# A change to a kernel

A Trainium2 kernel in raw Bass. Each change is traced through the code before it is run; then its result is given, and at the end why.

## The inputs

From the reference program:

~~~python
D_MODEL = 1024
BATCH = 1
SEQ = 256
DEPTH = 1
PLE_DIM = 256
D_POOL = 512
POOL_WINDOWS = (2, 4, 8, 16)
N_POOL_GROUPS = len(POOL_WINDOWS)
POOL_GROUP = D_POOL // N_POOL_GROUPS
D_ATTN = D_MODEL - D_POOL
N_HEADS = 8
HEAD_DIM = D_ATTN // N_HEADS
MOBA_BLOCK = 256
MOBA_TOPK = 3
Q_CHUNK = 32
NUM_BUCKETS = 32
MAX_DISTANCE = 128
D_FF = 2816
CONV_WIDTH = 3
EPS = 1e-6
D_IN = D_POOL + 3 * D_ATTN
DEPTH_2 = 2
N_MEM = 256
N_MIXERS = 3
HEAD_DIM_2 = 64
MIX_HEADS = 12
MIX_WIDTH = MIX_HEADS * HEAD_DIM_2
XA_HEADS = 4
XA_WIDTH = XA_HEADS * HEAD_DIM_2
OUT_IN = MIX_WIDTH + XA_WIDTH
ROPE_THETA = 500000.0
ROT_DIM = HEAD_DIM_2 // 4
LN_EPS = 1e-5
RMS_EPS = 1e-6
DEEPNORM_ALPHA = (2.0 * DEPTH_2) ** 0.25
DEEPNORM_BETA = (8.0 * DEPTH_2) ** -0.25
NSA_KV_HEADS = 4
NSA_GROUP = MIX_HEADS // NSA_KV_HEADS
NSA_KV_WIDTH = NSA_KV_HEADS * HEAD_DIM_2
CMP_LEN = 32
CMP_STRIDE = 16
CMP_HIDDEN = 128
SEL_BLOCK = 64
SEL_TOPK = 16
WINDOW = 512
NSA_QBLOCK = 32
MLA_Q_RANK = 256
def setup_inputs(seed=0):
    out = dict(first_inputs(seed))
    for name, value in second_inputs(seed + 1).items():
        if name != "x":
            out[name + "_2"] = value
    return out
def setup_inputs(seed=0):
    import zlib
    import numpy as np
    out = dict(_drawn_inputs(seed))
    spreads = {}
    factors = {'conv_b': 3.584,
     'nsa_cmp_pe_2': 6.227,
     'mla_q_norm_2': 8.0,
     'mla_kv_norm_2': 8.0,
     'moe_b_grp_2': 6.314,
     'moe_b_exp_2': 8.0}
    for name, (base, spread) in spreads.items():
        noise = np.random.default_rng([zlib.crc32(name.encode()), seed]).standard_normal(out[name].shape)
        drawn = base * np.exp(spread * noise) if base else spread * noise
        out[name] = __import__('jax').numpy.asarray(drawn.astype(out[name].dtype))
    for name, factor in factors.items():
        out[name] = (out[name] * factor).astype(out[name].dtype)
    return out
~~~

## The kernel

This version passes the check below. Parts that the changes do not touch are left out, as marked.

~~~python
from contextlib import ExitStack
import numpy as np
import concourse.bass as bass
from concourse import mybir
F32 = mybir.dt.float32
F32R = mybir.dt.float32r
I32 = mybir.dt.int32
ALU = mybir.AluOpType
ACT = mybir.ActivationFunctionType
AX = mybir.AxisListType
T, D = 256, 1024
KC = 8
# ... lines 13 to 16 left out
CAP = 64
NCMP = 15
TWO_PI_INV = float(np.float32(1.0 / (2.0 * np.pi)))
MAGIC = float(1.5 * 2.0 ** 23)
def two_pi_parts():
    parts, rest = [], 2.0 * np.pi
    for _ in range(4):
        m, e = np.frexp(rest)
        p = np.ldexp(np.floor(m * 512.0) / 512.0, e)
        parts.append(float(p))
        rest -= p
    return parts
def constants():
    ident = np.eye(128, dtype=np.float32)
# ... lines 31 to 55 left out
    row = np.broadcast_to(row, (128, row.size))
    return np.ascontiguousarray(np.concatenate(
        [ident, causal, np.ascontiguousarray(cok).reshape(128, 30), row, ident[::-1],
         (p < np.arange(128)[None, :]).astype(np.float32), np.ones((128, 128), np.float32),
         np.broadcast_to(np.arange(CAP, dtype=np.float32) - 1000.0, (128, CAP)),
         np.concatenate([np.eye(CAP)] * 2)], axis=1), np.float32), onehot
C_ID, C_MASK, C_COK, C_INV, C_CNT, C_RANK, C_FLIP, C_UP, C_ONE, C_IOTA = 0, 128, 384, 414, 438, 502, 506, 634, 762, 890
C_TWO = C_IOTA + CAP
C_ALL = C_TWO + CAP
class Queue:
# ... lines 66 to 68 left out
    def wait(self, *toks):
        for tok in toks:
            if tok is None:
                continue
            if isinstance(tok, list):
                self.wait(*tok)
                continue
            sem, n = tok
            if self.seen.get(sem.name, 0) < n:
                self.seen[sem.name] = n
                self.ops.append(("wait", sem, n))
    def do(self, fn, *toks, inc=True):
        self.wait(*toks)
        if self.serial and self.count:
            self.wait((self.sem, self.count))
        if not inc:
            self.ops.append(("op", fn, None, 0))
            return None
        self.count += 1
        self.ops.append(("op", fn, self.sem, 1))
        return (self.sem, self.count)
    def dma(self, fn, sem, *toks):
        self.wait(*toks)
        self.ops.append(("op", fn, sem, 16))
    def emit(self, eng, ops=None):
        for op in self.ops if ops is None else ops:
            if op[0] == "wait":
# ... lines 96 to 102 stand in the diff
            elif op[0] == "level":
                eng.drain()
                eng.sem_inc(self.sem, op[1])
            else:
                ins = op[1](eng)
                if op[2] is not None:
                    ins.then_inc(op[2], op[3])
class Place:
    made = []
    def __init__(self, ap):
        self.ap, self.free = ap, []
        Place.made.append(self)
class Slot:
    def __init__(self, ap, sems):
        self.ap, self.halves = ap, [Place(ap[:, 0:2048]), Place(ap[:, 2048:4096])]
# ... lines 118 to 122 left out
    free = property(None, give)
class Ring:
    def __init__(self, places):
        self.places, self.at = places, 0
    def take(self):
        p = self.places[self.at % len(self.places)]
        self.at += 1
        return p
def build(nc, ins, out, const, onehot, scratch):
    ctx = ExitStack()
    Place.made.clear()
    with ctx:
# ... lines 135 to 138 left out
        PE, V, S, G, SP = (Queue(sem(n)) for n in ("s_pe", "s_dve", "s_act", "s_pool", "s_sp"))
        G.serial = V.serial = S.serial = True
        banks = [Place(ctx.enter_context(nc.psum_tensor(f"ps{i}", [128, 512], F32))) for i in range(8)]
        work = Ring(banks[0:4])
# ... lines 143 to 145 left out
        for i in range(NSLOT):
            if i == NSLOT - 2:
                with ExitStack() as same:
                    cuts = Ring([Place([same.enter_context(nc.sbuf_tensor(f"{n}{j}", [128, 1024], F32R))
                                        for n in ("phi", "plo")]) for j in range(4)])
            slots.append(Slot(sb(f"w{i}", [128, 4096]), (sem(f"s_wa{i}"), sem(f"s_wb{i}"))))
        wring, mring = Ring(slots[:NSLOT - 2]), Ring(slots)
# ... lines 153 to 156 left out
        def fork(count, tok, short, long):
            queues = (PE, V, S, G, SP)
# ... lines 159 to 161 left out
            rings = (wring, mring, cuts, work, Lb, Pb, Tb)
            at = [r.at for r in rings]
            free = [list(p.free) for p in Place.made]
            n0, pre = [h.n for p in slots for h in p.halves], list(ahead)
            ends = []
            for path in (short, long):
                for q, (c, seen, _) in zip(queues, start):
# ... lines 169 to 171 left out
                for p, f in zip(Place.made, free):
# ... lines 173 to 181 left out
            for k, q in enumerate(queues):
                two = [e[0][k] for e in ends]
                q.count = max(c for c, _, _ in two) + 1
                if q is SP:
                    q.count -= 1
                else:
                    for c, _, ops in two:
# ... lines 189 to 192 left out
            for p in Place.made:
                p.free = list(join)
            return join
        def stream(*parts, halves=False):
            if ahead:
                return ahead.pop(0)
            sl = (mring if halves else wring).take()
            toks = []
            for h, (dst, src) in zip(sl.halves, parts):
                SP.dma(lambda e, d=dst(sl.ap), s=src: e.dma_start(d, s), h.sem,
# ... lines 203 to 215 left out
        hT = sb("hT", [128, KC, T])
# ... lines 217 to 239 left out
        ident = cst[:, C_ID:C_ID + 128]
# ... lines 241 to 248 left out
        def ar(n):
            a = arena[:, ar_at[0]:ar_at[0] + n]
            ar_at[0] += n
            assert ar_at[0] <= 12360
            return a
# ... lines 254 to 311 left out
        def gain(i, row, after=None):
            g = gains[i]
            G.dma(lambda e, a=g.ap, r=row: e.dma_start(a[:, :], r.partition_broadcast(128)), g.sem, g.free, after)
# ... lines 315 to 327 left out
        def evac(dst, src, tok, scale=None, eng=None):
            if eng is None:
                flip[0] ^= 1
                eng = "S" if flip[0] else "V"
            if eng == "S":
                if scale is None:
                    return S.do(lambda e: e.copy(dst, src), tok)
                return S.do(lambda e: e.mul(dst, src, scale), tok)
            if scale is None:
                return V.do(lambda e: e.tensor_copy(dst, src), tok)
            return V.do(lambda e: e.tensor_scalar(dst, src, scale, None, ALU.mult), tok)
        def evac2(dst, src, tok, scale=None):
# ... lines 340 to 412 left out
        def turn_row(t, src, dst, tok, eng=None):
# ... lines 414 to 468 left out
        def out_proj(pair, ltok, use, row):
# ... lines 470 to 473 left out
            for t in range(2):
                for j, (pc, k) in enumerate(pcs):
                    PE.wait(k)
                    for q in range(2):
                        d = three(bks[t].ap[:, :], [a[:, 2 * j + q, t * 128:t * 128 + 128] for a in pair],
                                  [a[:, q * 512:q * 512 + 512] for a in pc.ap], j == 0 and q == 0, j == 3 and q == 1,
                                  inc=q == 1)
# ... lines 481 to 523 left out
        def attention(jobs, ready, pair_out):
            n = len(jobs)
            for i in range(n + 3):
# ... lines 527 to 568 left out
                if 2 <= i <= n + 1:
# ... lines 570 to 573 left out
                    for o, (q, s) in enumerate(todo):
                        d = PE.do(lambda e, o=o, q=q, s=s, b=bk.ap, P=j["P"].ap: e.transpose(
                            b[:, o * 128:o * 128 + 128], P[:, q * 256 + s * 128:q * 256 + s * 128 + 128], ident),
                            inc=(o == len(todo) - 1))
# ... lines 578 to 582 left out
                if i >= 3:
# ... lines 584 to 591 left out
                    for o, (l, r) in enumerate(mm):
                        d = PE.do(lambda e, o=o, l=l, r=r, b=ob.ap, hp=hp, t=t, n=len(mm): e.matmul(
                            b[hp:hp + 64, t * 128:t * 128 + 128], l, r, start=(o == 0), stop=(o == n - 1)),
                            inc=(o == len(mm) - 1))
# ... lines 596 to 641 left out
        bk = work.take()
# ... lines 643 to 645 left out
        bk.free = [T_col]
# ... lines 647 to 654 left out
        for k in range(3):
            a1 = V.do(lambda e, k=k: e.tensor_scalar(ang[:, k, :], inv, posf[:, k:k + 1], None, ALU.mult), a0, T_cst)
# ... lines 657 to 671 left out
        def rope(x1, x2, k, lo, hi, heads, tmp, tok, p=128):
            n = hi - lo
            c, s = trig[0:p, 0, k, lo:hi], trig[0:p, 1, k, lo:hi]
            for _ in heads:
                c, s = c.unsqueeze(1), s.unsqueeze(1)
            c, s = c.broadcast_to([p, *heads, n]), s.broadcast_to([p, *heads, n])
            V.wait(tok, T_trig)
            V.do(lambda e: e.tensor_tensor(tmp[0], x1, c, ALU.mult))
            V.do(lambda e: e.tensor_tensor(tmp[1], x2, s, ALU.mult))
            V.do(lambda e: e.tensor_tensor(tmp[2], x1, s, ALU.mult))
            a = V.do(lambda e: e.tensor_tensor(tmp[3], x2, c, ALU.mult))
            V.do(lambda e: e.tensor_tensor(x1, tmp[0], tmp[1], ALU.subtract), a)
            return V.do(lambda e: e.tensor_tensor(x2, tmp[2], tmp[3], ALU.add))
        a = G.do(lambda e: e.memset(relx[32:33, :], 1.0))
        bk = work.take()
# ... lines 687 to 689 left out
        bk.free = [k]
# ... lines 691 to 697 left out
        bk = work.take()
        d = PE.do(lambda e, b=bk.ap: e.transpose(b[:, 0:32], pes[0:32, :], ident[0:32, 0:32]), bk.free)
        T_peT = V.do(lambda e, b=bk.ap: e.tensor_copy(peT, b[:, 0:32]), d)
        bk.free = [T_peT]
# ... lines 702 to 709 left out
        def keep(dst, key, scale=None):
# ... lines 711 to 746 left out
        for g in range(4):
            src, tok = uT[:, g, :], toks["u"]
            for s in range(g + 1):
                sh = 1 << s
                dst = (pA, pB)[s % 2]
# ... lines 752 to 820 left out
            def take(c, b, d, u=u, two=two):
                two.append((b, d, []))
                if c == 1:
                    conv(u, two)
                return two[c][2]
            feat3((hTr, yTr), T_h2, 512, lambda c, h: h * 256 + c * 128, take)
        bk = work.take()
# ... lines 828 to 832 left out
        bk.free = [T_pT]
# ... lines 834 to 854 left out
        for pc, _ in pcs:
# ... lines 856 to 870 left out
        sl.free = [d]
# ... lines 872 to 897 left out
        def turn_cols(src, c0, chunks, dst, tok, scale=None, step=128, eng=None):
            res = []
            for c in range(0, chunks, 2):
                bk = work.take()
                PE.wait(bk.free, tok)
                m = min(2, chunks - c)
                for q in range(2 * m):
                    cc, t = c + q // 2, q % 2
                    a = src[:, t, c0 + cc * step:c0 + cc * step + 128]
                    d = PE.do(lambda e, b=bk.ap, q=q, a=a: e.transpose(b[:, q * 128:q * 128 + 128], a, ident),
                              inc=(q == 2 * m - 1))
                k = evac(dst[:, c:c + m, :], bk.ap[:, 0:m * 256].rearrange("p (c t) -> p c t", c=m), d, scale, eng)
# ... lines 910 to 921 left out
        r2 = [sm(2) for _ in range(5)]
        pick = sm(32).rearrange("p (t g j) -> p t g j", t=2, g=4)
        gate = sm(32).rearrange("p (t n) -> p t n", t=2)
        rank = cst[:, C_RANK:C_RANK + 4].unsqueeze(1).broadcast_to([128, 2, 4])
        def bc(a, n=4):
            return a.unsqueeze(2).broadcast_to([128, 2, n])
        def first_max(dst, src, mx, tok):
# ... lines 929 to 932 left out
            return V.do(lambda e: e.tensor_tensor(dst, c4, bc(r2[4]), ALU.is_equal), a)
# ... lines 934 to 936 left out
        def moe(i, tok, after):
# ... lines 938 to 941 left out
            def unit(kind, ex):
                w = ins[{"g": "moe_w_gate_2", "u": "moe_w_up_2", "d": "moe_w_down_2"}[kind]][i, ex]
# ... lines 944 to 953 left out
            def weights(kind, ex):
                assert todo.pop(0) == (kind, ex)
                sl, wt = stream(*unit(kind, ex), halves=True)
                return sl, wt, wview(sl, 4, 1024) if kind == "d" else wview(sl, KC, 512)
            parts, dn, cut = [], {}, [0]
            def split(eng=V):
# ... lines 960 to 962 left out
                kind, j = "gu"[r // 4], r % 4
                cut[0] += 1
                if j == 0:
                    if kind == "u" and ex:
                        dn[ex - 1] = weights("d", ex - 1)
                    now[:] = weights(kind, ex)
                sl, wt, wv = now
# ... lines 970 to 973 left out
                a = S.do(lambda e: e.copy(hi[:, :, :], src), wt, pc.free)
                k = eng.do(lambda e: e.tensor_tensor(lo[:, :, :], src, hi[:, :, :].bitcast(F32), ALU.subtract), a, wt)
                if j % 2:
                    sl.halves[j // 2].free = [k]
                parts.append((pc, k))
            now = []
            lgT = Lb.take()
            for t in range(2):
                T_xT = turn_row(t, x, hT, tok[t], "SV"[t])
                bk = work.take()
                PE.wait(bk.free, T_xT, T_small)
                for k in range(KC):
                    d = PE.do(lambda e, b=bk.ap, t=t, k=k: e.matmul(
                        b[0:20, 0:128], wge[:, i, k, :], hT[:, k, t * 128:t * 128 + 128],
                        start=(k == 0), stop=(k == KC - 1)), inc=(k == KC - 1))
                kl = S.do(lambda e, b=bk.ap, t=t: e.copy(lgT.ap[0:20, t * 128:t * 128 + 128], b[0:20, 0:128]), d, lgT.free)
                bk.free = [kl]
            for _ in range(4):
                split(G)
            gate0 = tuple(now)
            bk = work.take()
            PE.wait(bk.free, kl)
            for t in range(2):
                d = PE.do(lambda e, b=bk.ap, t=t: e.transpose(
                    b[:, t * 20:t * 20 + 20], lgT.ap[0:20, t * 128:t * 128 + 128], ident[0:20, 0:20]), inc=(t == 1))
            lgT.free = [d]
            a = V.do(lambda e, b=bk.ap: e.tensor_tensor(
                lg, b[:, 0:40].rearrange("p (t n) -> p t n", t=2),
                bge[:, i, :].unsqueeze(1).broadcast_to([128, 2, 20]), ALU.add), d)
            bk.free = [a]
            gmax, gs, m1, m2 = r2[0], r2[1], r2[2], r2[3]
            a = first_max(ohg, lg[:, :, 0:4], gmax, a)
            a = V.do(lambda e: e.tensor_tensor(
                pick, lg[:, :, 4:20].rearrange("p t (g j) -> p t g j", g=4),
                ohg.unsqueeze(3).broadcast_to([128, 2, 4, 4]), ALU.mult), a)
# ... lines 1009 to 1013 left out
            sel = V.do(lambda e: e.tensor_tensor(
                pick, ohg.unsqueeze(3).broadcast_to([128, 2, 4, 4]), oh1.unsqueeze(2).broadcast_to([128, 2, 4, 4]),
                ALU.mult), a)
            def gates():
# ... lines 1018 to 1027 left out
                return V.do(lambda e: e.tensor_tensor(
                    gate.rearrange("p t (g j) -> p t g j", g=4), ohg.unsqueeze(3).broadcast_to([128, 2, 4, 4]),
                    w4.unsqueeze(2).broadcast_to([128, 2, 4, 4]), ALU.mult))
            bk = work.take()
            up, one = cst[:, C_UP:C_UP + 128], cst[:, C_ONE:C_ONE + 128]
            PE.wait(bk.free, sel)
            for col, rows_, l, t, first, last in ((0, 128, up, 0, True, True), (16, 128, one, 0, True, False),
                                                  (16, 128, up, 1, False, True), (32, 1, one[:, 0:1], 0, True, False),
                                                  (32, 1, one[:, 0:1], 1, False, True)):
                d = PE.do(lambda e, b=bk.ap, c=col, r=rows_, l=l, t=t, f=first, z_=last: e.matmul(
                    b[0:r, c:c + 16], l, pick[:, t, :, :].rearrange("p g j -> p (g j)"), start=f, stop=z_), inc=last)
# ... lines 1039 to 1044 left out
            def short():
                todo[:] = order[1:]
                ur, yb = Ring(banks[0:2]), banks[2:4]
                P4 = hT[:, :, :].rearrange("p c t -> p (c t)").rearrange("p (t e s) -> p t e s", t=2, e=16)
                Pg4 = z[:, :, :].rearrange("p t (e s) -> p t e s", e=16)
                kP = []
                def places(e0, e1):
                    n = e1 - e0
                    for t in range(2):
                        io = cst[:, C_IOTA:C_IOTA + CAP].unsqueeze(1).broadcast_to([128, n, CAP])
                        pt = pos[:, t * 16 + e0:t * 16 + e1].unsqueeze(2).broadcast_to([128, n, CAP])
# ... lines 1056 to 1059 left out
                def gather(p, hf):
# ... lines 1061 to 1065 left out
                    for c in range(4):
                        for t in range(2):
                            d = PE.do(lambda e, b=bk.ap, c=c, t=t, kc=4 * hf + c: e.matmul(
                                b[:, c * 128:c * 128 + 128], x[:, t, kc * 128:kc * 128 + 128],
                                P4[:, t, 2 * p:2 * p + 2, :].rearrange("p e s -> p (e s)"),
                                start=(t == 0), stop=(t == 1)), inc=(c == 3 and t == 1))
                    def keep():
                        v = xg.ap.rearrange("p (e k h s) -> p h k e s", e=2, k=KC, h=2)
                        b4 = bk.ap[:, :].rearrange("p (c e s) -> p c e s", c=4, e=2)
                        part = [[v[:, h, 4 * hf:4 * hf + 4, ee, :] for h in range(2)] for ee in range(2)]
                        for ee, (hi, lo) in enumerate(part):
                            k = S.do(lambda e, hi=hi, ee=ee: e.copy(hi, b4[:, :, ee, :]), d, xg.free)
                        V.wait(k)
                        for ee, (hi, lo) in enumerate(part):
                            k = V.do(lambda e, hi=hi, lo=lo, ee=ee: e.tensor_tensor(
                                lo, b4[:, :, ee, :], hi.bitcast(F32), ALU.subtract))
# ... lines 1082 to 1084 left out
                def way_back(p):
                    bk, bt = ur.take(), bts.take()
                    PE.wait(bk.free, kG)
                    for t in range(2):
                        d = PE.do(lambda e, b=bk.ap, t=t: e.transpose(
                            b[:, t * 128:t * 128 + 128], Pg4[:, t, 2 * p:2 * p + 2, :].rearrange("p e s -> p (e s)"),
                            ident), inc=(t == 1))
# ... lines 1092 to 1140 left out
                for ex in range(16):
# ... lines 1142 to 1144 left out
                    for gv in range(2):
                        bk = ur.take()
                        PE.wait(bk.free)
                        for j in range(4):
                            pc, kp = parts.pop(0)
                            PE.wait(kp, kx[j // 2])
                            for q in range(2):
                                c0 = (ex % 2) * 1024 + (2 * j + q) * 128
                                for w in pc.ap:
                                    d = PE.do(lambda e, b=bk.ap, xg=xg.ap, c0=c0, w=w, q=q, f=(j == 0 and q == 0
                                              and w is pc.ap[0]), z_=(j == 3 and q == 1 and w is pc.ap[1]): e.matmul(
                                        b[:, :], xg[:, c0:c0 + 128], w[:, q, :], start=f, stop=z_),
                                        inc=(q == 1 and w is pc.ap[1]))
# ... lines 1158 to 1160 left out
                            if prev is not None:
                                for _ in range((0, 1, 1, 2, 2, 1, 1, 0)[4 * gv + j]):
                                    next(prev)
                        r = (Lb, Pb)[gv].take()
                        k = evac(r.ap[:, :], bk.ap[:, :], [d, *r.free], eng="S")
# ... lines 1166 to 1182 left out
                    for gv, (r, k) in enumerate(raw):
                        PE.wait(k)
                        for f in range(4):
                            d = PE.do(lambda e, b=bk.ap, o=(gv * 4 + f) * CAP, r=r.ap, f=f: e.matmul(
                                b[:, o:o + CAP], r[:, f * 128:f * 128 + 128], cst[:, C_TWO:C_TWO + CAP],
                                start=True, stop=True), inc=(f == 3))
# ... lines 1189 to 1191 left out
                    a = S.do(lambda e, b=bk.ap, t=tm.ap: e.activation(t, b[:, 0:4 * CAP], ACT.Silu), d, tm.free)
                    a = V.do(lambda e, b=bk.ap, t=tm.ap, h=hd.ap: e.tensor_tensor(
                        h, t, b[:, 4 * CAP:8 * CAP], ALU.mult), a, hd.free)
# ... lines 1195 to 1198 left out
                for _ in prev:
# ... lines 1200 to 1202 left out
            def long():
                todo[:] = order[1:]
                bk = work.take()
                PE.wait(bk.free, T_gates)
                for t in range(2):
                    d = PE.do(lambda e, b=bk.ap, t=t: e.transpose(
                        b[0:16, t * 128:t * 128 + 128], gate[:, t, :], ident), inc=(t == 1))
                T_gT = V.do(lambda e, b=bk.ap: e.tensor_copy(gT[0:16, :], b[0:16, 0:256]), d)
                bk.free = [T_gT]
                def down(ex, hd, toks_h, sl, wt, wv):
# ... lines 1213 to 1215 left out
                    for f in range(4):
                        for o in range(4):
                            t, hf = o // 2, o % 2
                            d = PE.do(lambda e, o=o, t=t, hf=hf, f=f, wv=wv, hd=hd.ap: e.matmul(
                                acc[o].ap[:, :], hd[:, f * 256 + t * 128:f * 256 + t * 128 + 128],
                                wv[:, f, hf * 512:hf * 512 + 512], start=(ex == 0 and f == 0),
                                stop=(ex == 15 and f == 3)), inc=(f == 3 and o == 3))
# ... lines 1223 to 1225 left out
                for ex in range(16):
                    hd = hds.take()
                    sg, gt_, wg = weights("g", ex) if ex else gate0
                    dw = weights("d", ex - 1) if ex else None
                    su, ut_, wu = weights("u", ex)
                    bk = work.take()
                    d = PE.do(lambda e, b=bk.ap, ex=ex: e.matmul(
                        b[:, 0:256], ident[0:16, ex:ex + 1].broadcast_to([16, 128]), gT[0:16, :],
                        start=True, stop=True), bk.free, T_gT)
                    gbc = gbcs.take()
                    kb = S.do(lambda e, b=bk.ap, g=gbc.ap: e.copy(g, b[:, 0:256]), d, gbc.free)
                    bk.free = [kb]
                    toks_h = []
                    for f in range(4):
                        bk = work.take()
                        PE.wait(bk.free, gt_, ut_)
                        for gv, wv in ((0, wg), (1, wu)):
                            for k in range(KC):
                                d = PE.do(lambda e, b=bk.ap, gv=gv, wv=wv, k=k, f=f: e.matmul(
                                    b[:, gv * 256:gv * 256 + 256], wv[:, k, f * 128:f * 128 + 128], hT[:, k, :],
                                    start=(k == 0), stop=(k == KC - 1)), inc=(gv == 1 and k == KC - 1))
                        tm = tms.take()
                        a = S.do(lambda e, b=bk.ap, t=tm.ap: e.activation(t, b[:, 0:256], ACT.Silu), d, tm.free)
                        a = V.do(lambda e, b=bk.ap, t=tm.ap: e.tensor_tensor(t, t, b[:, 256:512], ALU.mult), a)
                        bk.free = [a]
                        k = G.do(lambda e, t=tm.ap, g=gbc.ap, h=hd.ap, f=f: e.tensor_tensor(
                            h[:, f * 256:f * 256 + 256], t, g, ALU.mult), a, kb, hd.free)
                        tm.free = [k]
                        toks_h.append(k)
                    gbc.free = [k]
                    sg.free = su.free = [d]
                    if prev is not None:
                        down(*prev, *dw)
                    prev = (ex, hd, toks_h)
                down(*prev, *weights("d", 15))
                fetch([(u, False) for u in after])
            ends = fork(most_i, T_most, short, long)
            res = []
            for t in range(2):
                for hf in range(2):
                    acc[2 * t + hf].free = [add_stats(t, hf, acc[2 * t + hf].ap, ends)]
                res.append(ln_row(t, i, 1))
            if i == 0:
# ... lines 1269 to 1275 left out
        pj = ar(2 * NP).rearrange("p (t n) -> p t n", t=2)
        qT2 = ar(6 * T).rearrange("p (c t) -> p c t", c=6)
        xqT = ar(2 * T).rearrange("p (c t) -> p c t", c=2)
        ksT = ar(5 * T).rearrange("p (c t) -> p c t", c=5)
        kwT = ar(5 * T).rearrange("p (c t) -> p c t", c=5)
        kvf = ar(4 * T)
        kvX = [a[:, 0:5, :] for a in (hT, yT)]
# ... lines 1283 to 1285 left out
        tmp4 = [sm(96) for _ in range(4)]
        pv = []
        T_ar = T_x3
        for c in range(6):
            n = 512 if c < 5 else 36
            def keep_pj(t, b, tok, c=c, n=n):
                k = evac(pj[:, t, c * 512:c * 512 + n], b[:, 0:n], [tok, *T_ar])
# ... lines 1293 to 1296 left out
        for kv in range(2):
            X, done = kvX[kv], []
            done.append(G.do(lambda e, X=X: e.memset(X[:, 4, :], 0.0), pv))
            done.append(G.do(lambda e, X=X, kv=kv: e.tensor_copy(X[:, 4, 0:32:2], peT[:, kv * 16:kv * 16 + 16]), T_peT))
            for c in range(0, 5, 2):
                bk = work.take()
                PE.wait(bk.free, pv)
                m = min(2, 5 - c)
                for q in range(2 * m):
                    c0 = 704 + kv * 256 + (c + q // 2) * 64
                    d = PE.do(lambda e, b=bk.ap, q=q, c0=c0: e.transpose(
                        b[:, q * 128:q * 128 + 128], pj[:, q % 2, c0:c0 + 128], ident), inc=(q == 2 * m - 1))
                w = bk.ap[:, 0:m * 256].rearrange("p (c t) -> p c t", c=m)
                lo = 1 if c == 0 else 0
                k = S.do(lambda e, X=X, c=c, m=m, w=w, lo=lo: e.copy(X[0:64, c + lo - 1:c + m - 1, :], w[0:64, lo:m, :]), d)
                if c < 4:
                    k = S.do(lambda e, X=X, c=c, w=w: e.copy(X[64:128, c:c + 2, 0:T - 1], w[64:128, :, 1:T]))
                bk.free = [k]
                done.append(k)
            done.append(G.do(lambda e, X=X: e.memset(X[64:128, 0:4, T - 1:T], 0.0)))
            T_kc.append(done)
        for t in range(2):
            h12 = pj[:, t, 0:768].rearrange("p (h d) -> p h d", h=12)
            tq = [a.rearrange("p (h d) -> p h d", h=12) for a in tmp4]
            k = rope(h12[:, :, 0:8], h12[:, :, 8:16], t, 0, 8, [12], tq, [*pv, d])
            for b0 in (1280, 1792):
                h4 = pj[:, t, b0:b0 + 256].rearrange("p (h d) -> p h d", h=4)
                tk = [a[:, 0:32].rearrange("p (h d) -> p h d", h=4) for a in tmp4]
                k = rope(h4[:, :, 0:8], h4[:, :, 8:16], t, 0, 8, [4], tk, None)
# ... lines 1326 to 1329 left out
        kcp = ar(384)
        kcm = [kcp[:, 64:320].rearrange("p (h d) -> p h d", h=4), ar(256).rearrange("p (h d) -> p h d", h=4)]
        kcB = sm(180).rearrange("p (a c q n) -> p a c q n", a=2, c=3, q=2)
        T_zero = G.do(lambda e: e.memset(kcB, 0.0), T_ar)
        T_pad = [G.do(lambda e, a=a: e.memset(kcp[:, a:a + 64], 0.0), T_ar) for a in (0, 320)]
# ... lines 1335 to 1337 left out
        for kv in range(2):
            wv = sl.ap[:, kv * 2048:kv * 2048 + 2048].rearrange("p (c h) -> p c h", c=16)
            bk = work.take()
            PE.wait(wt, T_kc[kv], bk.free)
            for c in range(16):
                d = PE.do(lambda e, b=bk.ap, c=c, kv=kv, wv=wv: e.matmul(
                    b[:, 0:75].rearrange("p (h n) -> p h n", h=5), wv[:, c, :], kvX[kv][:, :, 2 * c:2 * c + 225:16],
                    start=(c == 0), stop=(c == 15)), inc=(c == 15))
            if kv == 1:
                sl.free = [d]
            S.do(lambda e, b=bk.ap, kv=kv: e.copy(hs[:, kv:kv + 1], b[:, 60:61]), d)
            a = S.do(lambda e, b=bk.ap, kv=kv: e.activation(hid[:, kv, :], b[:, 0:60], ACT.Silu, bias=hs[:, kv:kv + 1]))
            bk.free = [a]
            bk = work.take()
# ... lines 1352 to 1363 left out
        bk = work.take()
# ... lines 1365 to 1376 left out
        bk.free = [T_kcT]
        pc = [ar(180).rearrange("p (h n) -> p h n", h=12) for _ in range(2)]
        T_pc, T_ex, cms = [], [], [sm(48).rearrange("p (q h) -> p q h", q=4)] * 2
        for t in range(2):
            bk = work.take()
            PE.wait(bk.free, T_q, T_kcT)
            for c in range(6):
                d = PE.do(lambda e, b=bk.ap, c=c, t=t: e.matmul(
                    b[:, c * 30:c * 30 + 30], qT2[:, c, t * 128:t * 128 + 128],
                    kcB[:, c // 3, c % 3, :, :].rearrange("p q n -> p (q n)"), start=True, stop=True), inc=(c == 5))
            p3, cm = pc[t], cms[t]
            a = V.do(lambda e, b=bk.ap, p3=p3, t=t: e.scalar_tensor_tensor(
                p3, b[:, 0:180].rearrange("p (h n) -> p h n", h=12), -1.0,
                cbias[:, t, :].unsqueeze(1).broadcast_to([128, 12, NCMP]), ALU.mult, ALU.add), d, T_cb)
            bk.free = [a]
            a = V.do(lambda e, cm=cm, p3=p3: e.tensor_reduce(cm[:, 0, :], p3, AX.X, ALU.max), a)
            a = V.do(lambda e, cm=cm, p3=p3: e.tensor_tensor(
                p3, p3, cm[:, 0, :].unsqueeze(2).broadcast_to([128, 12, NCMP]), ALU.subtract), a)
# ... lines 1395 to 1398 left out
        T_xq = turn_cols(pj, 2340, 2, xqT, pv, -0.125, eng="S")
        for t in range(2):
            p3, cm = pc[t], cms[t]
            okb = cok[:, t, :].unsqueeze(1).broadcast_to([128, 12, NCMP])
# ... lines 1403 to 1408 left out
            a = V.do(lambda e, cm=cm, p3=p3: e.tensor_tensor(
                p3, p3, cm[:, 3, :].unsqueeze(2).broadcast_to([128, 12, NCMP]), ALU.mult), a)
            T_pc.append(a)
        for c in range(6):
            bk = work.take()
            PE.wait(bk.free, T_pc)
            for q in range(4):
                h, t = 2 * c + q // 2, q % 2
                d = PE.do(lambda e, b=bk.ap, q=q, h=h, t=t: e.transpose(
                    b[0:NCMP, q * 128:q * 128 + 128], pc[t][:, h, :], ident), inc=(q == 3))
            T_PcT = evac(PcT2[c][0:NCMP, :, :],
# ... lines 1420 to 1449 left out
        hds = Ring([Place(ar(1024)) for _ in range(2)])
        gbcs = Ring([Place(ar(256)) for _ in range(2)])
        tms = Ring([Place(ar(256)) for _ in range(3)])
        gT = ar(256)
        xgs = Ring([Place(a[:, :]) for a in xgr])
        pieces = Ring([Place(a) for a in zip(whr, wlr)])
        yes = Ring([Place(yT[:, 4 * i:4 * i + 4, :].rearrange("p c t -> p (c t)")) for i in range(2)])
        six = [Place(t.ap[:, h:h + 256]) for t in Tb.places for h in (0, 256)]
        bts, hds1, tms1 = Ring(six[0:3]), Ring(six[3:5]), Ring(six[5:6])
        w_m = ins["mla_w_in_2"][0]
        u_uq = (lambda a: a[:, 0:2304].rearrange("p (c n) -> p c n", c=2),
                ins["mla_w_uq_2"][0].rearrange("(c p) n -> p c n", p=128))
        u_ukv = (lambda a: a[:, 0:1536], ins["mla_w_ukv_2"][0])
        T_xb = moe(0, T_xa, [[cols(w_m, KC, 0, 512)], [cols(w_m, KC, 512, 160)], [cols(ins["w_out_2"][1], KC, 0, 512)]])
        T_y.clear()
        T_xT = turn(x, (hTr, yTr), T_xb)
        start([by_cols(w_m, 0, 512), by_cols(w_m, 512, 160)] + [by_cols(ins["w_out_2"][1], n0, 512) for n0 in (0, 512)])
        ar_at[0] = 0
        pm = ar(2 * 672).rearrange("p (t n) -> p t n", t=2)
        cqT = ar(2 * T).rearrange("p (c t) -> p c t", c=2)
        ckT = ar(T).rearrange("p (c t) -> p c t", c=1)
        xqT2 = ar(2 * T).rearrange("p (c t) -> p c t", c=2)
        qks = [Place(ar(768).rearrange("p (t h d) -> p t h d", t=2, h=4)) for _ in range(2)]
        trq = [ar(64).rearrange("p (h d) -> p h d", h=4) for _ in range(4)]
        vm = ar(2 * 768).rearrange("p (t h d) -> p t h d", t=2, h=12)
        qT3 = ar(12 * T).rearrange("p (h t) -> p h t", h=12)
        kT3 = ar(12 * T).rearrange("p (h t) -> p h t", h=12)
        assert ar_at[0] <= 12360
        pv2 = []
        for n0, n in ((0, 512), (512, 160)):
            def keep_pm(t, b, tok, n0=n0, n=n):
                k = evac(pm[:, t, n0:n0 + n], b[:, 0:n], [tok, *T_xb])
                pv2.append(k)
                return k
            tok3((hTr, yTr), T_xT, n, keep_pm)
        sqm = sm(4).rearrange("p (n t) -> p n t", n=2)
# ... lines 1486 to 1488 left out
        for t in range(2):
            for n, (c0, w) in enumerate(((0, 256), (256, 128))):
                a = S.do(lambda e, t=t, n=n, c0=c0, w=w: e.activation(
                    jk.ap[:, 0:w], pm[:, t, c0:c0 + w], ACT.Square, accum_out=sqm[:, n, t:t + 1]), pv2)
        jk.free = [a]
        r0 = rsqrt(rsm[:, 0, :], sqm[:, 0, :], 1e-6, 1.0 / 256, a)
        r1 = rsqrt(rsm[:, 1, :], sqm[:, 1, :], 1e-6, 1.0 / 128, a)
        for t in range(2):
            V.do(lambda e, t=t: e.tensor_scalar(pm[:, t, 0:256], pm[:, t, 0:256], rsm[:, 0, t:t + 1], None, ALU.mult), r0)
            kn = V.do(lambda e, t=t: e.tensor_scalar(pm[:, t, 256:384], pm[:, t, 256:384], rsm[:, 1, t:t + 1], None,
                                                     ALU.mult), r1)
        tr = [tmp4[i][:, 0:16] for i in range(4)]
        for t in range(2):
            kr = rope(pm[:, t, 384:400], pm[:, t, 400:416], t, 8, 24, [], tr, pv2)
        T_xq2 = turn_cols(pm, 416, 2, xqT2, pv2, -0.125)
        T_cq = []
        bk = work.take()
        PE.wait(bk.free, kn)
        for q in range(4):
            d = PE.do(lambda e, b=bk.ap, q=q: e.transpose(
                b[:, q * 128:q * 128 + 128], pm[:, q % 2, (q // 2) * 128:(q // 2) * 128 + 128], ident), inc=(q == 3))
        for c in range(2):
            k = V.do(lambda e, b=bk.ap, c=c: e.tensor_scalar(
                cqT[:, c, :], b[:, c * 256:c * 256 + 256], colv[:, QN + c:QN + c + 1], None, ALU.mult), d)
        bk.free = [k]
        T_cq.append(k)
        bk = work.take()
        PE.wait(bk.free)
        for q in range(2):
            d = PE.do(lambda e, b=bk.ap, q=q: e.transpose(
                b[:, q * 128:q * 128 + 128], pm[:, q, 256:384], ident), inc=(q == 1))
        k = V.do(lambda e, b=bk.ap: e.tensor_scalar(
            ckT[:, 0, :], b[:, 0:256], colv[:, KN:KN + 1], None, ALU.mult), d)
        bk.free = [k]
        T_ck = [k]
        slq, qt_ = stream(u_uq)
        slk, kt_ = stream(u_ukv)
        wq_, wk_ = wview(slq, 2, 1152), slk.ap[:, 0:1536]
        T_q3 = []
        for piece in range(3):
            for kind in range(2):
                qk = qks[kind]
                kt2 = []
                for t in range(2):
                    bk = work.take()
                    if kind == 0:
                        PE.wait(bk.free, qt_, T_cq)
                        for k in range(2):
                            d = PE.do(lambda e, b=bk.ap, k=k, t=t, p=piece: e.matmul(
                                b[:, 0:384], cqT[:, k, t * 128:t * 128 + 128], wq_[:, k, p * 384:p * 384 + 384],
                                start=(k == 0), stop=(k == 1)), inc=(k == 1))
                        slq.free = [d]
                        a = evac(qk.ap[:, t, :, :], bk.ap[:, 0:384].rearrange("p (h d) -> p h d", h=4), [d, *qk.free])
                        bk.free = [a]
                        a = rope(qk.ap[:, t, :, 64:80], qk.ap[:, t, :, 80:96], t, 8, 24, [4],
                                 trq, a)
                        kt2.append(a)
                    else:
                        d = PE.do(lambda e, b=bk.ap, t=t, p=piece: e.matmul(
                            b[:, :], ckT[:, 0, t * 128:t * 128 + 128], wk_[:, p * 512:p * 512 + 512],
                            start=True, stop=True), bk.free, kt_, T_ck)
                        slk.free = [d]
                        b4 = bk.ap[:, :].rearrange("p (h d) -> p h d", h=4)
                        a1 = S.do(lambda e, b4=b4, t=t, qk=qk: e.copy(qk.ap[:, t, :, 0:64], b4[:, :, 0:64]), d, qk.free)
                        a2 = S.do(lambda e, b4=b4, t=t, p=piece: e.copy(vm[:, t, 4 * p:4 * p + 4, :], b4[:, :, 64:128]))
                        bk.free = [a2]
                        a3 = G.do(lambda e, t=t, qk=qk: e.tensor_copy(
                            qk.ap[:, t, :, 64:96], pm[:, t, 384:416].unsqueeze(1).broadcast_to([128, 4, 32])),
                            kr, qk.free)
                        kt2 += [a2, a3]
                        T_q3.append(a2)
                dst = qT3 if kind == 0 else kT3
                for hh in range(2):
                    bk = work.take()
                    PE.wait(bk.free, kt2)
                    for q in range(4):
                        h, t = 2 * hh + q // 2, q % 2
                        d = PE.do(lambda e, b=bk.ap, q=q, h=h, t=t, qk=qk: e.transpose(
                            b[0:96, q * 128:q * 128 + 128], qk.ap[:, t, h, :], ident), inc=(q == 3))
                    h0 = 4 * piece + 2 * hh
                    a = evac(dst[0:96, h0:h0 + 2, :], bk.ap[0:96, :].rearrange("p (h t) -> p h t", h=2), d,
                             -float(96.0 ** -0.5) if kind == 0 else None)
                    bk.free = [a]
                    T_q3.append(a)
                qk.free = [d]
        def mla(h, t):
            mk, w = msk(t)
            return dict(S=[(qT3[0:96, h, t * 128:t * 128 + 128], kT3[0:96, h, 0:w], w, mk, None)],
                        v=[[vm[:, s, h, :] for s in range(2)]])
        attention(pair_jobs(12, mla), T_q3, mix_out)
        cross(1, xqT2, T_xq2)
        T_xa = join(1)
        T_mixed = list(T_xa)
        T_fin = moe(1, T_xa, [])
        for t in range(2):
            SP.dma(lambda e, t=t: e.dma_start(out[0, t * 128:t * 128 + 128, :], x[:, t, :]), s_out, T_fin[t])
        SP.wait((s_out, 32))
        block = ctx.enter_context(nc.Block())
        @block.sync
        def _(e):
            SP.emit(e)
        @block.tensor
        def _(e):
            PE.emit(e)
        @block.vector
        def _(e):
            V.emit(e)
        @block.scalar
        def _(e):
            S.emit(e)
        @block.gpsimd
        def _(e):
            G.emit(e)
# ... lines 1602 to 1606 left out
def kernel(**inputs):
# ... lines 1608 to 1613 left out
    def give(name, a):
        arrays[name] = a
        return nc.dram_tensor(name, a.shape, _mybir.dt.from_np(a.dtype), kind="ExternalInput").ap()
# ... lines 1617 to 1620 left out
    scratch = nc.dram_tensor("bias_rows", (8, 384), F32, kind="Internal").ap()
    out = nc.dram_tensor("out", (1, T, D), F32, kind="ExternalOutput").ap()
# ... lines 1623 to 1625 left out
~~~

## The check

Each version is built for the chip and then run in the instruction-level simulator with its race detector on. The run must end, and the outputs must be finite and agree with the reference within bounds. A version can fail by a data race, a semaphore race, a deadlock, NaN or inf, wrong values, a read of memory that it has not written, or a refusal by the build. The simulator fills memory that was never written with NaN and refuses most reads of bytes that still belong to an earlier tile.

## Change 1, to the kernel above

~~~diff
--- before.py
+++ after.py
@@ -96,7 +96,7 @@
                 eng.wait_ge(op[1], op[2])
             elif op[0] == "branch":
                 n = eng.value_load(op[1], min_val=0, max_val=T)
-                with eng.If(n <= CAP):
+                with eng.If(n <= 10):
                     self.emit(eng, op[2])
                 with eng.Else():
                     self.emit(eng, op[3])
~~~

### Trace

1. The diff has one hunk, in `Queue.emit`. It changes the predicate of the emitted branch from `eng.If(n <= CAP)` to `eng.If(n <= 10)`. `CAP` stays 64 everywhere else, as in `C_TWO`, `C_ALL`, `places` and the iota width. No buffer, bank, semaphore, shape or queue list is altered; only the arm taken at run time can differ.

2. What is `n`? It is `eng.value_load(op[1], min_val=0, max_val=T)`, loaded from the count passed as `fork(most_i, T_most, short, long)`. The counting matmuls put column sums of `pick` at columns 32 to 47 of row 0, one per expert, accumulated over t=0 and t=1. The reduction into `most_i` is left out; its name and the comparison with the capacity 64 say it is the largest count. There are 256 tokens and 16 experts. With at least one expert per token the sum is at least 256, so the largest count is at least 16. Then `n <= 10` is false and both `moe` calls run `long`.

3. Can the engines disagree on the arm? `emit` is the one routine for SP, PE, V, S and G, and each loads the same count before the same constant comparison. No engine could take `short` while another takes `long`. A mixed-arm deadlock is closed by that shared predicate.

4. Is `short` ever taken with too many tokens for its slots? It holds 64 per expert, and any count <= 10 fits. Lowering the threshold only makes that arm safer. A threshold above 64 would have lost tokens; this one cannot.

5. Does `long` compute the same layer? For ex=0..15 it broadcasts gate row ex by `ident[0:16, ex:ex+1]` against `gT`, runs gate and up over all 256 tokens, multiplies by `gbc`, and accumulates the down product. At ex=0, f=0 each of four banks has `start` true; ex=7 has both flags false; ex=15, f=3 has `stop` true. A token not routed to ex has gate 0 and adds 0. No capacity is assumed, so large counts are handled.

6. Are its inputs whole? `gT` is copied under `PE.wait(bk.free, T_gates)`, and each broadcast matmul waits `T_gT`. `hT` comes from `turn_row`, whose `T_xT` PE already waited for the routing logits. `short` would overwrite `hT` as `P4`, but that code does not execute in this arm. `gate0` was loaded before the fork, and `PE.wait(bk.free, gt_, ut_)` covers it again. The four `split(G)` calls only read that slot.

7. Do gate and up share a PSUM bank badly? For each f, gate completes its 8 matmuls in columns 0:256 before up starts in 256:512. As the Trainium skill's PSUM page describes, the second start clears bits, not data, so the finished gate sum survives. Silu waits for `d`, the last up matmul. The V multiply waits `a`, and `bk.free = [a]` guards reuse.

8. Do the SBUF rings hold? With three `tms` places, f=3 reuses the first, and Silu waits `tm.free`, the G product token. `gbc.free = [k]` ends with the last G read; G is serial through `self.serial`. `hd.free` is waited by G, while its release inside `down` is partly left out. `sg.free = su.free = [d]` follows the last PE read, and a refill passes through `stream`.

9. The matmul slots alias `cuts`: the last two 16 KiB slots occupy 32 KiB, and 4 x 2 x 1024 x 4 bytes is also 32 KiB. Does `long` alone break this? `mring` is used by the weights of either arm; the guard lines are left out, so nothing printed shows an uncovered refill.

10. Are semaphore levels right after the other arm? `fork` restores starting state per path, takes `q.count = max(...) + 1` for the compute queues, and a `level` op drains and increments by the deficit. A longer or shorter arm thus reaches one agreed value. The exact deficit lines are left out, but are generated independently of 10 or 64. `return join` then gates `add_stats`, and `p.free = list(join)` gates every place made so far.

11. Build legality: an integer 10 replaces integer 64 in the same register comparison. Both arms were already emitted with unchanged operands, so space and instruction legality do not move.

12. Weighing: the forecast is that the general dense arm runs both times and gives matching values. The riskiest access is the reuse of weight and accumulator storage in `long` if earlier checks took only `short`; the printed closures are `sg.free = su.free = [d]` and the returned `join`. A latent fault in the unprinted parts of that arm remains possible, but no printed line shows one.

Verdict before the run: it passes the check (chance of passing: 87 in 100).

### Result

The version failed with a data race.

~~~text
RaceCondition: Single-core race (core 0)
WRITE(w0) without proper synchronization with prior op READ(w0) which is Pool instruction #101, but this WRITE is only synchronized with Pool instructions through #98. The current op is SDMA packets on HWDGE queue of SP (qSPDynamicHW) engines 0,1,2,3,4,5,6,7,8,9,10,11,12,13,14,15 (#78 on engine 0).
Prior Instruction I-18003 :  PL TensorTensor wait:S[s_pool]>=78 out=[dt.float32r@wlr0_set:[[1024, 128], [1, 1024]]] in=[dt.float32@w0_set:[[4096, 128], [1, 1024]], dt.float32@whr0_set:[[1024, 128], [1, 1024]]] op=AluOpType.subtract  update:S[s_pool]++1
Current Instruction I-370 :  SP DMACopy wait:S[s_pe]>=473 out=[dt.float32@w0_set:[[4096, 128], [512, 4], [1, 512]]] in=[dt.float32@in_moe_w_gate_2_set+1048576:[[512, 128], [65536, 4], [1, 512]]] queue=qSPDynamicHW mode=Copy oob_is_err=True cce_op=AluOpType.bypass single_packet=False ant_dge_precooked=True  update:S[s_wa0]+=16
~~~

## Trying a fix

The SP DMA refills w0, first half, with gate weights of layer 0, expert 2 (1048576 = 2 x 1024 x 512). It waits s_pe>=473, with Pool covered only through #98. The unfinished read is Pool #101, the subtract in `split(G)`, whose own wait is s_pool>=78. Before the fork, `split` leaves the G token in `sl.halves[j // 2].free`. In `long`, at ex=0, `sg.free = su.free = [d]` replaces it with the PE token, and `d` follows no split. The changed `eng.If(n <= 10)` selects this arm. The freed slot needs both tokens. `short` pops `parts` while the code is built, so the last split token is saved from it beside `gate0`; serial G makes it cover all four, and each subtract waits for its S copy. `split` itself releases correctly.

~~~diff
--- before.py
+++ after.py
@@ -991,5 +991,5 @@
             for _ in range(4):
                 split(G)
-            gate0 = tuple(now)
+            gate0, cut0 = tuple(now), parts[-1][1]
             bk = work.take()
             PE.wait(bk.free, kl)
@@ -1254,5 +1254,5 @@
                         toks_h.append(k)
                     gbc.free = [k]
-                    sg.free = su.free = [d]
+                    sg.free = su.free = [d] if ex else [d, cut0]
                     if prev is not None:
                         down(*prev, *dw)
~~~

The refill of the slot of `gate0` now waits for the last PE read and the fourth G split, hence for every S and G read of it. The splits precede the fork and need nothing from `long`, so no wait cycle arises, and no storage is added. The setter's body is left out but likely accepts a longer list. The main risk is another fault in `long`, whose later experts and second layer had not run at the stop. Chance of passing: 85 in 100.

The patched version passed the check.

The run confirms the cause and that no second fault stops `long`; the patched version was not run on a chip. The patch cures the fault and keeps the threshold of 10. At ex=0 the slot of `su`, which no pre-fork split read, also gets `cut0`, an order it does not need. "The unfinished read" says too much: the message calls #101 unordered, not unfinished. The setter's body was a guess, marked as likely.

## Why change 1 failed

A refill must be ordered after every reader of its slot, on whatever engine; the race message applies that rule and the printed release breaks it. With `CAP`, counts evidently were at most 64 and `short` ran, which keeps the token that `split` leaves in `sl.halves[j // 2].free`.

The missing order is real on a chip too, since a PE semaphore whose work follows no split says nothing of Pool's reads in the splits. But a torn read reaches only `lo`, and the printed `long` never consumes `parts`, so the output would likely be unharmed (not run).

The trace in hindsight. Step 8 went wrong. It accepted `sg.free = su.free = [d]` because it "follows the last PE read", assuming PE was the slot's only reader. Step 6 had already noted that "The four `split(G)` calls only read that slot", but treated reading as harmless. `PE.wait(bk.free, gt_, ut_)` carries no split token, and the arm's printed waits on Pool tokens cannot stand in: the Silu at f=3 waits `tm.free` together with expert 0's last `d`, and `toks_h` goes to `down` only after that.

Step 12 named the riskiest place correctly, weight-slot reuse in `long`, then offered the faulty line itself as its closure. Its claim that "no printed line shows one" is therefore false, and so is step 9's that "nothing printed shows an uncovered refill". Step 2's arm choice, step 7's bank order and step 9's 32 KiB sums hold. The patched version passes with the dense arm kept.

To carry over. When a change makes a run take a branch not exercised before, list every engine that read each buffer before the branch, and check that a `free = [...]` assignment inside it either keeps each reader's token or replaces it by a token that is ordered after that read.
